# A change to a kernel

A Trainium2 kernel in Tile. Each change is traced through the code before it is run; then its result is given, and at the end why.

## The inputs

From the reference program:

~~~python
D_MODEL = 1024
BATCH = 1
SEQ = 512
DEPTH = 2
GRID_W = 64
CTX_LEN = 256
RET_HEADS = 4
RET_DK = 64
RET_DV = 128
RET_CHUNK = 128
RET_QK_W = RET_HEADS * RET_DK
RET_V_W = RET_HEADS * RET_DV
NA_HEADS = 8
NA_DH = 64
NA_KH = 8
NA_KW = 16
NA_W = NA_HEADS * NA_DH
MLA_HEADS = 8
MLA_Q_RANK = 256
MLA_KV_RANK = 256
MLA_NOPE = 64
MLA_ROPE = 32
MLA_DV = 64
MLA_V_W = MLA_HEADS * MLA_DV
D_FF = 4 * D_MODEL
ROPE_BASE = 10000.0
Q_BLOCK = 128
EPS = 1e-5
DEEPNORM_ALPHA = (2 * DEPTH) ** 0.25
DEEPNORM_BETA = (8 * DEPTH) ** -0.25
IN_SPLITS = (RET_QK_W, RET_QK_W, RET_V_W, RET_V_W, RET_V_W, NA_W, NA_W, NA_W,
             MLA_Q_RANK, MLA_KV_RANK, MLA_ROPE, D_MODEL, D_MODEL, D_MODEL)
IN_WIDTH = sum(IN_SPLITS)
kernel_name = 'hybrid_retention_natten_mla_dit_block'
_drawn_inputs = setup_inputs
def setup_inputs(seed: int = 0) -> dict:
    key = jax.random.key(seed)
    ks = jax.random.split(key, 24)
    f32 = jnp.float32
    L = DEPTH
    D = D_MODEL
    def nrm(k, shape, s):
        return s * jax.random.normal(k, shape, f32)
    base_decay = -(5.0 + jnp.arange(RET_HEADS, dtype=f32)) * float(np.log(2.0))
    return {
        'x': nrm(ks[0], (BATCH, SEQ, D), 1.0),
        'c': nrm(ks[1], (BATCH, D), 1.0),
        'ctx': nrm(ks[2], (BATCH, CTX_LEN, D), 1.0),
        'c_ctx': nrm(ks[3], (D,), 1.0),
        'w_ada': nrm(ks[4], (L, D, 6 * D), 0.5 * D ** -0.5),
        'b_ada': nrm(ks[5], (L, 6 * D), 0.01),
        'w_in': nrm(ks[6], (L, D, IN_WIDTH), D ** -0.5),
        'ret_log_decay': base_decay + nrm(ks[7], (L, 2, RET_HEADS), 0.1),
        'ret_gn_gain': 1.0 + nrm(ks[8], (L, RET_V_W), 0.02),
        'na_rpb': nrm(ks[9], (L, NA_HEADS, 2 * NA_KH - 1, 2 * NA_KW - 1), 0.1),
        'mla_q_norm': 1.0 + nrm(ks[10], (L, MLA_Q_RANK), 0.02),
        'mla_w_qup': nrm(ks[11], (L, MLA_Q_RANK, MLA_HEADS * (MLA_NOPE + MLA_ROPE)), MLA_Q_RANK ** -0.5),
        'mla_kv_norm': 1.0 + nrm(ks[12], (L, MLA_KV_RANK), 0.02),
        'mla_w_kvup': nrm(ks[13], (L, MLA_KV_RANK, MLA_HEADS * (MLA_NOPE + MLA_DV)), MLA_KV_RANK ** -0.5),
        'w_branch_ret': nrm(ks[14], (L, RET_V_W, D), DEEPNORM_BETA * RET_V_W ** -0.5),
        'w_branch_na': nrm(ks[15], (L, NA_W, D), DEEPNORM_BETA * NA_W ** -0.5),
        'w_branch_mla': nrm(ks[16], (L, MLA_V_W, D), DEEPNORM_BETA * MLA_V_W ** -0.5),
        'w_out': nrm(ks[17], (L, D, D), DEEPNORM_BETA * D ** -0.5),
        'w_ff1': nrm(ks[18], (L, D, D_FF), D ** -0.5),
        'w_ff2': nrm(ks[19], (L, D_FF, D), DEEPNORM_BETA * D_FF ** -0.5),
        'ln_gain': 1.0 + nrm(ks[20], (L, 2, D), 0.02),
        'ln_bias': nrm(ks[21], (L, 2, D), 0.01),
    }
def setup_inputs(seed=0):
    import zlib
    import numpy as np
    out = dict(_drawn_inputs(seed))
    spreads = {}
    factors = {'ctx': 5.032,
     'c_ctx': 4.182,
     'b_ada': 6.997,
     'ret_log_decay': 26.352,
     'ret_gn_gain': 8.0,
     'na_rpb': 64.0,
     'mla_q_norm': 8.0,
     'mla_w_qup': 8.0,
     'mla_kv_norm': 8.0,
     'mla_w_kvup': 5.608,
     'w_branch_na': 5.199,
     'w_branch_mla': 5.796,
     'ln_bias': 2.685}
    for name, (base, spread) in spreads.items():
        noise = np.random.default_rng([zlib.crc32(name.encode()), seed]).standard_normal(out[name].shape)
        drawn = base * np.exp(spread * noise) if base else spread * noise
        out[name] = jnp.asarray(drawn.astype(out[name].dtype))
    for name, factor in factors.items():
        out[name] = (out[name] * factor).astype(out[name].dtype)
    return out
~~~

## The kernel

This version passes the check below. Parts that the changes do not touch are left out, as marked.

~~~python
import math
from contextlib import ExitStack
import concourse.bass as bass
import concourse.tile as tile
from concourse import mybir
from concourse._compat import with_exitstack
F32 = mybir.dt.float32
F32R = mybir.dt.float32r
BF16 = mybir.dt.bfloat16
AF = mybir.ActivationFunctionType
ALU = mybir.AluOpType
AX = mybir.AxisListType.X
PSUM = bass.MemoryType.PSUM
DEPTH = 2
D = 1024
KT = D // 128
NX = 512
NZ = 256
# ... lines 19 to 21 left out
NEG = -1.0e30
MLA_SCALE = 96.0 ** -0.5
N_DBL = 30
N_SGL = 13
N_PT = 2
N_FT = 3
N_W = 3
N_IDLE = (1, 5)
N_PIN = 39
KEPT = (2, 3, 4)
# ... lines 32 to 40 stand in the diff
class Units:
    def __init__(self):
        self.index = {}
        self.blocks = []
    def add(self, key, block):
        self.index[key] = len(self.blocks)
        self.blocks.append(block)
OFF = {}
_o = 0
for _n, _w in (("rq", 256), ("rk", 256), ("rv", 512), ("gf", 512), ("gb", 512), ("nq", 512), ("nk", 512),
# ... lines 51 to 53 left out
def unit_index():
    keys = []
    for l in range(DEPTH):
        keys += [(l, "ada", c) for c in range(48)]
# ... lines 58 to 69 left out
    return {k: i for i, k in enumerate(keys)}
def pack_weights(inp):
# ... lines 72 to 74 left out
    def fm(w):
        k = w.shape[0] // 128
        return w.reshape(k, 128, w.shape[1]).transpose(1, 0, 2).reshape(128, -1)
    swap = np.concatenate([np.arange(16, 32), np.arange(16)])
    for l in range(DEPTH):
# ... lines 80 to 82 left out
        for c in range(48):
            w = wa[:, 128 * c : 128 * c + 128]
            put(("ada", c), fm(w) if (l, c) in ADA_PE else w.T)
        for n, c in (("rq", 2), ("rk", 2), ("nq", 4), ("nk", 4), ("pq", 2), ("pkv", 2), ("g0", 8), ("g1", 8), ("g2", 8)):
            for i in range(c):
                s = OFF[n] + 128 * i
                put((n, i), fm(wi[:, s : s + 128]))
        kr = wi[:, OFF["pkr"] : OFF["pkr"] + 32]
        put(("pkr", 0), fm(np.concatenate([kr, kr[:, swap], kr, kr[:, swap]], axis=1)))
        for n in ("rv", "gf", "gb", "nv"):
            for i in range(2):
                s = OFF[n] + 256 * i
                for j in range(2):
                    put((n, i, j), fm(wi[512 * j : 512 * j + 512, s : s + 256]))
# ... lines 97 to 101 left out
        kn = kv[:, :, :64].reshape(256, 512)
        put(("kup", 0), kn.reshape(2, 128, 4, 128).transpose(1, 2, 0, 3).reshape(128, -1))
        for i in range(2):
            put(("vup", i), fm(kv[:, 4 * i : 4 * i + 4, 64:].reshape(256, 256)))
        for b, n in enumerate(("w_branch_ret", "w_branch_na", "w_branch_mla")):
# ... lines 107 to 109 left out
        for i in range(8):
            put(("out", i), fm(inp["w_out"][l][:, 128 * i : 128 * i + 128]))
        for j in range(8):
            for i in range(4):
                s = 512 * j + 128 * i
                put(("ff1", j, i), fm(inp["w_ff1"][l][:, s : s + 128]))
# ... lines 116 to 135 left out
def pack_bias(rpb):
    import numpy as np
    out = np.full((DEPTH, 8, 2, 128, 2, 256), NEG, np.float32)
    for b in range(4):
        qc, qr = np.divmod(np.arange(128), 8)
        kc, kr = np.divmod(np.arange(256), 8)
# ... lines 142 to 144 left out
        dr = kr[None] - qr[:, None] + 7
# ... lines 146 to 178 left out
class Fill:
    def __init__(self):
        self.urgent = []
        self.jobs = []
        self.credit = 0.0
        self.after = None
    def step(self):
        for queue in (self.urgent, self.jobs):
            while queue:
                c = next(queue[0], None)
                if c is not None:
                    if self.after:
                        self.after(c)
                    return c
                queue.pop(0)
        return None
    def feed(self, want):
        self.credit += want
        while self.credit > 0:
            c = self.step()
# ... lines 199 to 202 left out
    def finish(self, gen):
        if gen in self.urgent:
            self.urgent.remove(gen)
        for _ in gen:
            pass
    def rest(self):
        while self.step() is not None:
            pass
class Pending:
# ... lines 212 to 214 left out
    def add(self, gen):
        self.queue.append(gen)
    def step(self):
        for queue in (self.queue, self.late):
            while queue:
                if next(queue[0], "end") != "end":
                    return
                queue.pop(0)
# ... lines 223 to 225 left out
    def rest(self):
        while self.queue or self.late:
            self.step()
def cost(columns):
    return columns / 2400.0
@with_exitstack
def block_kernel(ctx, tc, xT, zT, cond, wu, sp, bias, tab, out):
    nc = tc.nc
    IDX = unit_index()
    const = ctx.enter_context(tc.tile_pool(name="const", bufs=1))
    dbls = ctx.enter_context(tc.tile_pool(name="dbls", bufs=N_DBL))
    sgls = ctx.enter_context(tc.tile_pool(name="sgls", bufs=N_SGL))
    pts_ = ctx.enter_context(tc.tile_pool(name="pts", bufs=N_PT))
    fts = ctx.enter_context(tc.tile_pool(name="fts", bufs=N_FT))
    wraw = ctx.enter_context(tc.tile_pool(name="wraw", bufs=3))
    graw = ctx.enter_context(tc.tile_pool(name="graw", bufs=1))
    wsp = ctx.enter_context(tc.tile_pool(name="wsp", bufs=N_W))
    small = ctx.enter_context(tc.tile_pool(name="small", bufs=4))
    dram = ctx.enter_context(tc.tile_pool(name="dram", bufs=1, space=bass.MemoryType.DRAM))
    ps_d = ctx.enter_context(tc.tile_pool(name="ps_d", bufs=3, space=PSUM))
# ... lines 246 to 249 left out
    def nm(s):
        count[0] += 1
        return f"{s}_{count[0]}"
    def dbl(s="d"):
        return dbls.tile([128, 1024], F32, tag="dbl", name=nm(s))
    def sgl(s="s"):
        return sgls.tile([128, 512], F32, tag="sgl", name=nm(s))
    def ft(s="f"):
        return fts.tile([128, 512], F32, tag="ft", name=nm(s))
    def bank_d():
        return ps_d.tile([128, 512], F32, tag="pd", name=nm("pd"))
# ... lines 261 to 265 left out
        return ps_s.tile([128, 512], F32, tag="pss", name=nm("pss"))
    def banks_s():
        return ps_s.tile([128, 1024], F32, tag="pss", name=nm("pss"))
# ... lines 269 to 277 left out
    fill, pend = Fill(), Pending()
    def hi_of(dst, src, scale=1.0):
        act.activation(R(dst), src, AF.Copy, scale=scale)
# ... lines 281 to 291 left out
    for l in range(DEPTH):
        t = const.tile([128, SP_N], F32, name=f"sp{l}")
        sync.dma_start(t, sp[l])
        spt.append(t)
# ... lines 296 to 301 left out
    dve.memset(ones, 1.0 / D)
    def load(*key, spare=False):
        raw = dbl("wraw") if spare else wraw.tile([128, 1024], F32, tag="wraw", name=nm("wraw"))
        fetch_in(raw, wu[IDX[key]])
        return raw
    def weight(*key, own=False, spare=False):
        raw = load(*key, spare=spare)
        if own:
            w = (dbl("w"), dbl("w"))
        else:
            t = wsp.tile([128, 2, 1024], F32, tag="wsp", name=nm("wsp"))
            w = (t[:, 0], t[:, 1])
        hi_of(w[0], raw)
        lo_of(w[1], raw, w[0])
        return w
    def mm3(ps, a, b, start, stop):
        pe.matmul(ps, R(a[0]), R(b[0]), start=start, stop=False)
        pe.matmul(ps, R(a[0]), R(b[1]), start=False, stop=False)
        pe.matmul(ps, R(a[1]), R(b[0]), start=False, stop=stop)
    def cut(pair, cols):
        return (pair[0][:, cols], pair[1][:, cols])
    def fm(ps, w, off, h, ks, nk):
        for k in ks:
            o = off + 128 * k
            mm3(ps, cut(w, slice(o, o + 128)), h[k], k == 0, k == nk - 1)
    def fm_groups(w, off, groups, nk):
        r = []
        for h, n in groups:
            p = bank_d()[:, :n]
            fm(p, w, off, h, range(nk), nk)
            r.append(p)
# ... lines 333 to 338 left out
    silu = [dram.tile([1, D], F32, name=f"silu{i}") for i in range(2)]
    def cond_tiles():
        ts = [pts_.tile([128, 1536], F32, tag="pt", name=nm("cond")) for _ in range(2)]
        return [t[:, :D] for t in ts] + [ts[0][:, D:].bitcast(BF16)]
    def conditioning(banks):
        v = v_cond
        h = sgl("silu")[:, :16].rearrange("p (t k) -> p t k", t=2)
        act.activation(h, v, AF.Tanh, scale=0.5)
        dve.scalar_tensor_tensor(v, h, 1.0, v, ALU.add, ALU.mult)
        cs = cond_tiles()
        for t in range(2):
            for i in range(2):
                ps = banks()
                spread(ps, 0, v[:, t, 4 * i : 4 * i + 4], 512)
                dst = cs[t][:, 512 * i : 512 * i + 512]
# ... lines 354 to 357 left out
        return v, cs
# ... lines 359 to 368 left out
    def conditioning_again():
        cs = cond_tiles()
        for t in range(2):
            sync.dma_start(cs[t], silu[t].partition_broadcast(128))
        return cs
    def modulation(l, c, raw, cs, pinned=False):
        nt = 2 if c < 16 or l < DEPTH - 1 else 1
        for t in range(nt):
            i = dve.tensor_tensor_reduce(cs[2], raw, cs[t], 0.5, spt[l][:, SP_BADA + c : SP_BADA + c + 1], ALU.mult, ALU.add, mods[l][:, c, t : t + 1])
            if pinned:
                tc.keep_in_program_order(i)
        adjust(mods[l][:, c, :nt], c)
    class Paced:
        def __init__(self, gen):
            self.gen, self.credit, self.done = gen, 0.0, 0
        def advance(self):
            self.done += 1
            return next(self.gen, "end") != "end"
        def step(self, rate):
            self.credit += rate
            while self.credit >= 1.0:
                self.credit -= 1.0
                self.advance()
        def until(self, n):
            while self.done < n and self.advance():
                pass
        def rest(self):
            while self.advance():
                pass
    def modulations(units, cs, roomy):
        def fetch(i):
            if i < len(units):
                t = dbl("ada") if i < roomy else graw.tile([128, 1024], F32, tag="graw", name=nm("graw"))
                sync.dma_start(t, wu[IDX[units[i][0], "ada", units[i][1]]])
                raws.append(t)
        units, raws = list(units), []
        fetch(0)
        if roomy:
            fetch(1)
        yield
        for i, u in enumerate(units):
            modulation(*u, raws[i], cs, True)
# ... lines 411 to 416 stand in the diff
        return [t[:, i * n : (i + 1) * n] for i in range(t.shape[-1] // n)]
    def new_operand(n, nk):
        if n == 512:
            return [tuple(halves(dbl("op"), 512)) for _ in range(nk)]
        if nk == 1:
            return [tuple(halves(sgl("op"), 256))]
        r = []
        for _ in range(nk // 2):
            a = halves(dbl("op"), 256)
            r += [(a[0], a[1]), (a[2], a[3])]
        return r
    def new_tiles(n, nk):
        r = []
        while len(r) < nk:
            r += halves(dbl("t"), n)
# ... lines 432 to 435 left out
    def affine_split(pair, src, scale, shift, eng, by_act=False):
        t = sgl("mh")[:, : src.shape[-1]]
        if by_act:
            act.activation(t, src, AF.Identity, scale=scale, bias=shift)
        else:
            dve.tensor_scalar(t, src, scale, shift, op0=ALU.mult, op1=ALU.add)
        act.activation(R(pair[0]), src, AF.Identity, scale=scale, bias=shift)
# ... lines 443 to 454 left out
    def soft(p, src, nmax, scale):
        s = tiny(2)
        act.activation(p, src, AF.Exp, bias=nmax, scale=scale, accum_out=s[:, 0:1])
# ... lines 458 to 492 left out
    def stacked(dst, src, scale, view, mixed):
        xs, lows = dst
        for o, x in enumerate(xs):
            r, q = (slice(0, 64), slice(64, 128))[:: 1 - 2 * o]
            hi_of(view(x)[r], src[r], scale)
            lo = x[q] if mixed else lows[o][r]
            dve.scalar_tensor_tensor(R(view(lo)), src[r], scale, view(x)[r], ALU.mult, ALU.subtract)
# ... lines 500 to 502 left out
    def stacked_scores(ps, mixed, cols, plain, pcols):
        for n, t in enumerate(plain):
# ... lines 505 to 527 left out
    def pipeline(items, lags, want, tick=None):
        n = len(items)
        for t in range(n + lags[-1]):
            for s, lag in enumerate(lags):
                if 0 <= t - lag < n:
                    items[t - lag][s]()
                fill.feed(want / len(lags))
            if tick:
                tick(t)
    def token_sums(cols):
        ps = bank_o()
        for terms, c in cols:
            for i, t in enumerate(terms):
# ... lines 541 to 545 left out
    class Normed:
        def __init__(self, l, gain, n, banks):
            self.g = [spt[l][:, gain + i : gain + i + 1] for i in range(2)]
            self.n = n
            self.raw = [sgl("pr")[:, :n] for _ in range(2)]
            self.sq = [sgl("sq")[:, :n] for _ in range(2)]
# ... lines 552 to 554 left out
        def sums(self):
            nt = self.n // 128
            ss = token_sums([([q[:, 128 * i : 128 * i + 128] for q in self.sq], i) for i in range(nt)])
            self.rs = tiny(nt)
            dve.tensor_scalar(self.rs, ss[:, :nt], D / 256.0, EPS, op0=ALU.mult, op1=ALU.add)
            pool.tensor_tensor(self.rs, self.rs, half[:, 0:1].broadcast_to([128, nt]), op=ALU.pow)
        def result(self):
            ps = bank_d()[:, : self.n]
            spread(ps, 0, self.rs, self.n)
            o = new_operand(self.n, 2)
            for i in range(2):
# ... lines 566 to 572 stand in the diff
        ys = [[dram.tile([128, n], F32, name=f"my{l}_{i}_{n}") for i in range(4)] for n in ((NX, NZ) if need else (NX,))]
        res.extend(ys)
        krd = [dram.tile([32, 1024], F32, name=f"kr{l}_{i}") for i in range(2)]
        lhss = tok_tiles(kn[0], NX) + tok_tiles(kn[1], NZ)
        state = {}
        def prep_rope():
            krx, krz = new_operand(NX, 1)[0], new_operand(NZ, 1)[0]
            ps, pz = kr or fm_groups(weight(l, "pkr", 0), 0, [(hx, NX), (hz, NZ)], KT)
            t = sgl("kr")
# ... lines 582 to 591 left out
        def fetch_values(hg):
            t = state["vw"] = sgl("vw")
            fetch_in(t, wu[IDX[l, "vup", hg]][:, :512])
        def prep_values(hg):
            vup = halves(dbl("vw"), 512)
            split_into(vup, state["vw"])
            vs = new_tiles(512, 6)
            for i0 in range(0, 6, 2):
                ps = bank_d()
# ... lines 601 to 605 left out
                yield cost(12 * 256)
            state["v", hg] = vs
        def fetch_pair(pair):
            t = state["w", pair] = graw.tile([128, 1024], F32, tag="graw", name=nm("wpair"))
            fetch_in(t[:, :512], wu[IDX[l, "qup", pair // 2]][:, 512 * (pair % 2) : 512 * (pair % 2) + 512])
            fetch_in(t[:, 512:768], wu[IDX[l, "kup", 0]][:, 256 * pair : 256 * pair + 256])
# ... lines 612 to 616 left out
        def prep_keys(pair):
            kup = split_weight(state["w", pair][:, 512:768])
            yield 0.0
            ts = [dbl("k") for _ in range(3)]
# ... lines 621 to 625 left out
            for src, dst2 in zip(fm_groups(kup, 0, [(kn[0], NX), (kn[1], NZ)], 2), (kx2, kz2)):
# ... lines 627 to 633 left out
            yield cost(6 * 768)
        def prep_query(head):
# ... lines 636 to 638 left out
            yield 0.0
            pq = fm_groups(qup, 0, [(qn[0], NX)] + ([(qn[1], NZ)] if need else []), 2)
# ... lines 641 to 648 left out
            if need:
                qz = new_operand(NZ, 1)[0]
                t = sgl("qz")[:, :NZ]
                act.activation(t[0:96], pq[1][0:96], AF.Copy, scale=MLA_SCALE)
# ... lines 653 to 655 left out
            yield cost(6 * (768 if need else 512))
# ... lines 657 to 659 left out
        jobs = {}
        def begin(head):
            for g in jobs.pop(head):
                fill.finish(g)
        def queue_next(head):
            if head == 7:
                ahead()
# ... lines 667 to 670 left out
            jobs.setdefault(head + 1, []).extend(new)
            fill.urgent.extend(new)
# ... lines 673 to 680 left out
        def x_item(head, i):
            st = {}
            pair, odd = head // 2, head % 2
            def s0():
# ... lines 685 to 693 left out
                p = st["p"] = dbl("p")[:, :768]
# ... lines 695 to 721 left out
        jobs[0] = [prep_keys(0), prep_query(0)]
        prep_rope()
        for g in jobs[0]:
            next(g)
        fill.feed(want)
        for _ in prep_values(0):
            pass
        fill.feed(want)
        for g in jobs[0]:
            fill.finish(g)
        fill.feed(want)
        items = []
        for head in range(8):
            items += [x_item(head, i) for i in range(4)] + ([z_item(head)] if need else [])
        def tick(t):
            if t == len(items) // 2 - 4:
                fetch_values(1)
# ... lines 739 to 744 stand in the diff
            self.l, self.hx, self.hz, self.need = l, hx, hz, need
            self.ys = [[dram.tile([128, n], F32, name=f"ny{l}_{i}_{n}") for i in range(4)]
                       for n in ((NX, NZ) if need else (NX,))]
            res.extend(self.ys)
            self.state = {}
            self.jobs = {}
        def values(self, hg):
            l = self.l
            lhss = tok_tiles(self.hx, NX) + tok_tiles(self.hz, NZ)
            wv = [weight(l, "nv", hg, j) for j in range(2)]
            vd = dram.tile([NX, 512], F32, name=f"vd{l}_{hg}")
            vz = new_tiles(512, 2)
            for i0 in range(0, 6, 2):
                ps = bank_d()
# ... lines 759 to 766 left out
                yield cost(48 * 256)
# ... lines 768 to 772 left out
        def project(self, name, pair, scale, zneed):
            w = weight(self.l, name, pair)
            query = name == "nq"
            ps = fm_groups(w, 0, [(self.hx, NX)] + ([(self.hz, NZ)] if zneed else []), KT)
            x = halves(dbl("nop"), 512)
            xl = None if query else halves(dbl("nlo"), 512)
            stacked((x, xl), ps[0].rearrange("p (r c) -> p c r", c=GW), scale, lambda t: t.rearrange("p (c r) -> p c r", c=GW), query)
            z = zl = None
            if zneed:
                z = halves(sgl("nop"), 256)
                zl = None if query else halves(sgl("nlo"), 256)
                stacked((z, zl), ps[1], scale, lambda t: t, query)
            self.state[name, pair] = ((x, xl), (z, zl))
            yield cost(24 * (768 if zneed else 512))
        def scores(self, ps, q, qcols, k, kcols, o):
            stacked_scores(ps, q[0][o], qcols, (k[0][o], k[1][o]), kcols)
        def pair_jobs(self, pair):
            return [self.project("nk", pair, 1.0, True), self.project("nq", pair, 0.125, self.need)]
        def start(self):
            t = graw.tile([128, 1024], F32, tag="graw", name=nm("zbias"))
# ... lines 793 to 795 left out
            self.jobs[0] = [self.values(0)] + self.pair_jobs(0)
            fill.urgent.extend(self.jobs[0])
        def begin(self, pair):
            for g in self.jobs.pop(pair):
                fill.finish(g)
# ... lines 801 to 806 left out
        def queue_next(self, pair, ahead):
            if pair < 3:
                self.jobs[pair + 1] = self.pair_jobs(pair + 1) + ([self.values(1)] if pair == 1 else [])
                fill.urgent.extend(self.jobs[pair + 1])
            if pair == NA_AHEAD:
                ahead()
        def x_item(self, pair, o, b, ahead):
# ... lines 814 to 818 left out
            def s0():
# ... lines 820 to 826 left out
                qx, _ = state["nq", pair]
# ... lines 828 to 836 left out
                if o == 0 and b == 0:
                    self.queue_next(pair, ahead)
            def s1():
                st["pt"] = transposed(st["p"], 4)
            def s2():
# ... lines 842 to 846 left out
                ops, tx = state["o"], state["tx"]
                j = b % 2
                vts = [vx[keys[0]][:, vc], vx[keys[1]][:, vc], vz[0][:, vc], vz[1][:, vc]]
                weighted(ops[:, 256 * j : 256 * j + 256], vts, st["pt"])
                if j:
                    gather_o(tx[:, 128 * b - 128 : 128 * b + 128].rearrange("p (b q) -> p b q", q=128), ops, 2)
# ... lines 853 to 878 left out
        def run(self, want, ahead):
            items = []
            for head in range(8):
                items += [self.x_item(head // 2, head % 2, b, ahead) for b in range(4)]
                if self.need:
                    items.append(self.z_item(head // 2, head % 2))
            pipeline(items, (0, 1, 3), want)
    def ret_gates(l, hx, hz, need, store):
        tiles = (tok_tiles(hx, NX) + tok_tiles(hz, NZ))[: 6 if need else 4]
        for p2 in range(2):
            for i in range(len(tiles)):
                store[p2, i] = [dram.tile([128, 256], F32, name=f"gd{l}_{p2}_{i}_{dr}") for dr in range(2)]
        for p2 in range(2):
            for dr, name in enumerate(("gf", "gb")):
                wg = [weight(l, name, p2, j) for j in range(2)]
                for i, lhs in enumerate(tiles):
                    p = bank_d()[:, :256]
                    token_major(p, lhs, wg, 4, KT)
                    g = ft("gt")[:, :256]
                    act.activation(g, p, AF.Tanh, scale=0.5)
                    dve.scalar_tensor_tensor(g, g, 1.0, p, ALU.add, ALU.mult)
                    sync.dma_start(store[p2, i][dr], g)
                    yield cost(24 * 256)
    class Retention:
        def __init__(self, l, hx, hz, need, gates, res):
            self.l, self.hx, self.hz, self.need, self.gates = l, hx, hz, need, gates
            self.ys = [[dram.tile([128, n], F32, name=f"ry{l}_{i}_{n}") for i in range(2)] + [None, None]
                       for n in ((NX, NZ) if need else (NX,))]
            res.extend(self.ys)
# ... lines 908 to 936 left out
        def prep(self, p2):
            l, need, lg = self.l, self.need, self.lg
            hx, hz = self.hx, self.hz
            tiles = tok_tiles(hx, NX) + tok_tiles(hz, NZ)
            cs = dbl("rot")
# ... lines 942 to 953 left out
            def rotated(name, scale, zneed, mixed):
                w = weight(l, name, p2)
                ps = fm_groups(w, 0, [(hx, NX)] + ([(hz, NZ)] if zneed else []), KT)
                a, b = sgl("ra"), sgl("rb")
                act.activation(a, ps[0], AF.Copy, scale=scale)
# ... lines 959 to 966 left out
                if zneed:
                    az = sgl("rz")[:, :NZ]
                    act.activation(az, ps[1], AF.Copy, scale=scale)
# ... lines 970 to 972 left out
            yield cost(24 * 768)
            wv = [weight(l, "rv", p2, j) for j in range(2)]
            vs = new_tiles(512, 6)
            def values(i):
                ps = bank_d()
# ... lines 978 to 982 left out
                return cost(48 * 256)
            yield values(0)
            kt = new_tiles(512, 6)
            for src, i0 in ((k32, 0), (kz32, 4)):
                nt = src.shape[-1] // 128
                ps = bank_d()
# ... lines 989 to 998 left out
                yield cost(512)
            gm = new_tiles(512, 2)
            for o in range(2):
                for dr in range(2):
                    c = 4 * dr + 2 * p2 + o
                    act.activation(gm[o][:, 256 * dr : 256 * dr + 256], dist[:, 256 * dr : 256 * dr + 256], AF.Exp, scale=lg[:, c : c + 1])
# ... lines 1005 to 1007 left out
            for dr in range(2):
                act.activation(qd[:, 256 * dr : 256 * dr + 256], qp[:, 256 * dr : 256 * dr + 256], AF.Exp, scale=self.lq[:, p2, dr : dr + 1])
            qx, qz, q32, _ = rotated("rq", 1.0, need, False)
            yield cost(24 * (768 if need else 512))
            for i in (2, 4):
                yield values(i)
            kvt = new_tiles(256, 3)
            kvs = []
            for c in range(3):
                ps = bank_d()
# ... lines 1018 to 1028 left out
                kvs.append(s)
                yield cost(8 * 256)
# ... lines 1031 to 1035 left out
            sts = [halves(dbl("st"), 512) for _ in range(2)]
# ... lines 1037 to 1045 left out
            for o in range(2):
# ... lines 1047 to 1051 left out
                x = halves(dbl("op"), 512)
# ... lines 1053 to 1056 left out
                qc.append(x)
            self.state[p2] = (qx, qz, kx, kz, vs, gm, sts, qc)
        def item(self, p2, o, c):
# ... lines 1060 to 1062 left out
            def s0():
# ... lines 1064 to 1066 left out
                for ct in range(2):
                    for dr in range(2):
                        sync.dma_start(gt[:, ct, dr], self.gates[p2, 2 * c + ct][dr][:, 128 * o : 128 * o + 128])
# ... lines 1070 to 1072 left out
                t, u = dbl("pf")[:, :768], dbl("pf")[:, :768]
# ... lines 1074 to 1081 left out
            def s1():
                qx, qz, kx, kz, vs, gm, sts, qc = self.state[p2]
                prob = st["p"]
                ops = [bank_t().rearrange("p (c h v) -> p c h v", c=2, h=2) for _ in range(2)]
                for ct in range(2):
                    for dr in range(2):
# ... lines 1088 to 1095 left out
                        if c < 2:
                            sv = sts[0 if (c == 0) == (dr == 0) else 1][dr]
                            mms.append((qc[o][dr][:, c0 + 128 * ct : c0 + 128 * ct + 128], sv[:, 256 * o : 256 * o + 256]))
                        for n, (a, b) in enumerate(mms):
                            pe.matmul(ops[dr][:, ct], R(a), R(b), start=n == 0, stop=n == len(mms) - 1)
                ov = st["ov"] = sgl("ro").rearrange("p (c t v) -> p c t v", c=2, t=2)
                for dr in range(2):
                    act.activation(ov[:, :, dr], ops[dr][:, :, 0], AF.Copy)
                    dve.tensor_tensor(ov[:, :, dr], ops[dr][:, :, 1], ov[:, :, dr], op=ALU.add)
# ... lines 1105 to 1117 left out
            def s2():
# ... lines 1119 to 1122 left out
                if c == 0:
                    self.state["y"] = [sgl("ry")[:, :n] for n in ((NX, NZ) if self.need else (NX,))]
                y = self.state["y"]
                dst = y[0][:, c0 : c0 + 256] if c < 2 else y[1]
                dve.tensor_scalar(dst, ps, spt[self.l][:, SP_GN + h : SP_GN + h + 1], 0.5, op0=ALU.mult, op1=ALU.mult)
                if c == (2 if self.need else 1):
                    for g in range(len(self.ys)):
                        if p2 == 0:
                            sync.dma_start(self.ys[g][h], y[g])
                        else:
                            self.ys[g][h] = y[g]
            return s0, s1, s2
# ... lines 1135 to 1145 stand in the diff
                    ps = bank_d()[:, :n]
                    fm(ps, w, 0, h, range(KT), KT)
                    t = ft("gate")[:, :n]
                    act.activation(t, ps, AF.Tanh, scale=0.5)
                    act.dma_start(store[b, f][g], t)
                    yield cost(24 * n)
    def branch_operands(sizes, y, ks, held=False):
        ops = [new_operand(n, len(ks)) for n in sizes]
        for i, k in enumerate(ks):
            for g, n in enumerate(sizes):
                t = y[g][k]
                if not held:
                    t = sgl("yb")[:, :n]
# ... lines 1159 to 1172 stand in the diff
        ops = [[o[g] for o in ops] for g in range(len(sizes))]
        for i, (f, g, n) in enumerate(tiles):
            if midway and i == len(tiles) // 2:
                midway()
            if f % 2 == 0 and g == 0:
                w = weight(l, "br", b, f // 2)
                if final and f == 0:
                    for ff, gg, nn in tiles[: 2 * len(sizes)]:
                        ps = (bank_d() if gg == 0 else bank_t())[:, :nn]
                        fm(ps, w, 512 * ff, ops[gg], range(3), 4)
                        early.append(ps)
            t = ahead
            if i + 1 < len(tiles):
                ahead = fetch(*tiles[i + 1])
            if early:
                ps = early.pop(0)
                fm(ps, w, 512 * (f % 2), ops[g], [3], 4)
            else:
                ps = bank_d()[:, :n]
                fm(ps, w, 512 * (f % 2), ops[g], range(4), 4)
            a = total[g][f]
            if fresh:
                dve.scalar_tensor_tensor(a, t, 1.0, ps, ALU.add, ALU.mult)
            else:
                s = sgl("ms")[:, :n]
                dve.scalar_tensor_tensor(s, t, 1.0, ps, ALU.add, ALU.mult)
# ... lines 1199 to 1205 stand in the diff
            self.s, self.q = sgl("lns")[:, :n], sgl("lnq")[:, :n]
            self.first = None
        def add(self, f, u):
            if f == 0:
                act.activation(self.q, u, AF.Square)
                self.first = u
                return
            t = sgl("lnt")[:, : self.n]
            act.activation(t, u, AF.Square)
            dve.tensor_tensor(self.q, self.q, t, op=ALU.add)
            dve.tensor_tensor(self.s, self.first if f == 1 else self.s, u, op=ALU.add)
    def layer_norm(l, which, tok, us, st, dst, lm, kind, ready):
        n, nt = st.n, st.n // 128
        yield
# ... lines 1220 to 1237 left out
        yield
# ... lines 1239 to 1243 left out
        for f in range(KT):
# ... lines 1245 to 1249 left out
            if dst is None:
                act.activation(u, u, AF.Identity, scale=gain[:, f : f + 1], bias=shift[:, f : f + 1])
                ready(f)
            if f % 2:
                yield
        def finish():
            for f in range(KT):
                tc.keep_in_program_order(act.activation(us[f], us[f], AF.Identity, scale=gain[:, f : f + 1], bias=shift[:, f : f + 1]))
                ready(f)
                yield
        if dst is not None and ready:
            pend.late.append(finish())
    NAMES = (("pkv", 0), ("pkv", 1), ("pq", 0), ("pq", 1))
    def first_weights(l, which, **kw):
        return [weight(l, *NAMES[i], own=i >= 2, **kw) for i in which]
    def outer(banks, ws, h, k):
        for ps, w in zip(banks, ws):
            fm(ps, w, 0, h, [k], KT)
    xd = [dram.tile([128, NX], F32, name=f"xd{f}") for f in range(KT)]
    def opening():
        idle = dbl("idle")
        dve.memset(idle, 0.0)
        ps = bank_o()
        def busy(n, t):
            for _ in range(n):
                pe.matmul(ps, idle[:, :128], t[:, :512], start=True, stop=True)
        busy(N_IDLE[0], idle)
        hx, hz = new_operand(NX, KT), new_operand(NZ, KT)
        v, cs = conditioning(bank_t)
        busy(N_IDLE[1], idle)
        bx = [bank_d(), bank_d(), bank_t(), bank_t()]
        bz = [bank_s()[:, :256], bank_s()[:, :256], bank_d()[:, :256]]
        def inputs(k):
            for kind in (1, 0):
                raw = dbl("ada")
                fetch_in(raw, wu[IDX[0, "ada", 8 * kind + k]])
                if kind:
                    modulation_pe(bank_o()[:, :2], 0, 8 * kind + k, raw, v)
                else:
                    modulation(0, k, raw, cs)
# ... lines 1290 to 1293 left out
        tiles = inputs(0)
        ws = first_weights(0, (0, 1), spare=True)
        ws += first_weights(0, (2, 3), spare=True)
        for k in range(KT):
            ahead = inputs(k + 1) if k + 1 < KT else None
            for h, t, tok in ((hx[k], tiles[0], 0), (hz[k], tiles[1], 1)):
                affine_split(h, t, mod(0, 1, k, tok), mod(0, 0, k, tok), dve)
            tiles = ahead
            if k > 0:
                outer(bx, ws, hx, k - 1)
                outer(bz, ws, hz, k - 1)
        outer(bx, ws, hx, KT - 1)
        outer(bz, ws, hz, KT - 1)
        for t in range(2):
            tc.keep_in_program_order(sync.dma_start(silu[t], cs[t][0:1]))
        return hx, hz, ws, bx, bz
    hx = hz = None
    start = None
    score_banks(2)
    for l in range(DEPTH):
        need = l < DEPTH - 1
        want = WANT[l]
        if l == 0:
            hx, hz, ws, bx, bz = opening()
            groups = [(hx, NX), (hz, NZ)]
# ... lines 1319 to 1321 left out
            b3 = bs3 = bank_s()[:, :256]
            fm(b3, ws[3], 0, hz, range(KT), KT)
            kn, kr = [kx_.result(), kz_.result()], None
            qx_ = Normed(0, SP_QN, NX, bx[2:])
            qx_.sums()
            qz_ = Normed(0, SP_QN, NZ, [bz[2], b3])
            qz_.sums()
        else:
            groups = [(hx, NX)]
            kn, qx_, qz_, kr = start
# ... lines 1332 to 1344 stand in the diff
        fill.finish(preps[0])
# ... lines 1346 to 1352 stand in the diff
            fill.after = lambda c: later.step(c * ADA_GATES)
        fill.rest()
        sizes = [n for _, n in groups]
        total = []
        fill.after = None
        ops = [branch_operands(sizes, y_mla, range(4)), [], []]
        fill.jobs.append(branch(l, 2, sizes, ops[0], g_mix, total, None, lambda: ops[1].extend(branch_operands(sizes, y_na, range(4)))))
        fill.jobs.append(branch(l, 1, sizes, ops[1], g_mix, total, None, lambda: ops[2].extend(branch_operands(sizes, y_ret, range(2)))))
        ret.run(1, want[3])
        fill.rest()
        ops[2] += branch_operands(sizes, y_ret, range(2, 4), True)
        yop = [new_operand(n, KT) for n in sizes]
        if need:
            bufs = [(1, NZ), (0, NX)]
            rounds = [(0, slice(0, NZ)), (1, slice(0, NX))]
        else:
            bufs = [(0, NX)]
            rounds = [(0, slice(0, 256)), (0, slice(256, 512))]
        us = [new_tiles(n, KT) for _, n in bufs]
# ... lines 1372 to 1378 stand in the diff
        h2 = [new_operand(n, KT) for _, n in bufs]
        def nothing(f):
            pass
        kept = {}
        def out_weight(f):
            if f in kept:
                return kept.pop(f)
            w = weight(l, "out", f, own=not need and r == 0 and f in KEPT)
# ... lines 1387 to 1393 stand in the diff
            yy = [cut(p, cols) for p in yop[b]]
            uu = [u[:, cols] for u in us[b]]
            st = Stats(n)
            def finish(f, ps):
                dve.scalar_tensor_tensor(uu[f], ps, mod(l, 2, f, tok), uu[f], ALU.mult, ALU.add)
                st.add(f, uu[f])
            f0 = 0
            if r == 0:
                early = [(out_weight(f), bank_d()[:, :n]) for f in range(3)]
                for w, ps in early:
                    fm(ps, w, 0, yy, range(KT - 1), KT)
                for f, (w, ps) in enumerate(early):
                    fm(ps, w, 0, yy, [KT - 1], KT)
                    finish(f, ps)
                f0 = 3
            for f in range(f0, KT):
                w = out_weight(f)
# ... lines 1411 to 1417 stand in the diff
            hx, hz = None, None
            h_next = [None, None]
        for j in range(8):
            apart = j in (0, 7)
            for rnd in [[r] for r in rounds] if apart else [[(b, slice(0, n)) for b, (_, n) in enumerate(bufs)]]:
                ns = [c.stop - c.start for _, c in rnd]
                hid = [new_operand(n, 4) for n in ns]
                hs = [([cut(p, c) for p in h2[b]], n) for (b, c), n in zip(rnd, ns)]
                for i in range(4):
                    w = weight(l, "ff1", j, i)
                    for g, ps in enumerate(fm_groups(w, 0, hs, KT)):
# ... lines 1429 to 1432 left out
                    later.step(0.0 if apart else ADA_MLP)
                    pend.step()
# ... lines 1435 to 1449 left out
                for i in range(4):
                    w = weight(l, "ff2", j, i)
                    if i == 0:
                        banks = []
                        for jj in range(2):
                            for g, n in enumerate(ns):
                                ps = (bank_d() if g == len(ns) - 1 else bank_t())[:, :n]
                                fm(ps, w, 512 * jj, hid[g], range(3), 4)
                                banks.append((g, jj, ps))
                        for g, jj, ps in banks:
                            fm(ps, w, 512 * jj, hid[g], [3], 4)
                            evacuate(g, jj, ps)
                    else:
                        for jj in range(2):
                            for g, n in enumerate(ns):
                                ps = bank_d()[:, :n]
                                fm(ps, w, 512 * jj, hid[g], range(4), 4)
                                evacuate(g, 2 * i + jj, ps)
                    later.step(0.0 if apart else ADA_MLP)
                    pend.step()
                if j == 5:
                    pend.rest()
                if j == 6:
                    later.rest()
                if last:
# ... lines 1475 to 1478 left out
                    if need:
                        h_next[tok] = new_operand(n, KT)
                    if tok == 0:
                        def ready(f, cols=cols, aa=aa):
                            sync.dma_start(xd[f] if need else out[128 * f : 128 * f + 128, cols], aa[f])
                    ln = layer_norm(l, 1, tok, aa, stats, h_next[tok] if need else None, l + 1, 0, ready)
                    pend.add(ln)
        if need:
            hx, hz = h_next
            pend.step()
            ws = first_weights(l + 1, range(4)) + [weight(l + 1, "pkr", 0, own=True)]
            bz = [bank_d()[:, :NZ] for _ in range(2)]
            fm(bz[0], ws[0], 0, hz, range(KT), KT)
            pend.step()
            fm(bz[1], ws[1], 0, hz, range(KT), KT)
            kz_ = Normed(l + 1, SP_KN, NZ, bz)
            pend.urgent()
            krz = bank_d()[:, :NZ]
            fm(krz, ws[4], 0, hz, range(KT), KT)
# ... lines 1498 to 1500 left out
            bx = [bank_d(), bank_d(), bank_t(), bank_t(), bank_d()]
            for k in range(KT):
                outer(bx, ws, hx, k)
# ... lines 1504 to 1509 left out
            pend.rest()
        else:
            pend.rest()
def kernel(**inputs):
# ... lines 1514 to 1516 left out
    inp = {k: np.ascontiguousarray(v) for k, v in inputs.items()}
    arrays = {
# ... lines 1519 to 1521 left out
        "wu": pack_weights(inp),
# ... lines 1523 to 1527 left out
    aps = {k: nc.dram_tensor(k, v.shape, mybir.dt.from_np(v.dtype), kind="ExternalInput").ap() for k, v in arrays.items()}
    o = nc.dram_tensor("outT", (D, NX), F32, kind="ExternalOutput").ap()
    with tile.TileContext(nc) as tc:
        block_kernel(tc, aps["xT"], aps["zT"], aps["cond"], aps["wu"], aps["sp"], aps["bias"], aps["tab"], o)
    r = run_bass_kernel_spmd(nc, [arrays], core_ids=[0])
    return np.ascontiguousarray(r.results[0]["outT"].T)[None]
~~~

## The check

Each version is built for the chip and then run in the instruction-level simulator with its race detector on. The run must end, and the outputs must be finite and agree with the reference within bounds. A version can fail by a data race, a semaphore race, a deadlock, NaN or inf, wrong values, a read of memory that it has not written, or a refusal by the build. The simulator fills memory that was never written with NaN and refuses most reads of bytes that still belong to an earlier tile. Tile gives a tile its slot at its first write; tiles of one tag take their slots in the order in which the code first writes them, while other ready work may be reordered; a deadlock over slots is found when the kernel is built. The race detector takes semaphore waits and drains, with what follows from them, as order. Queue order serves between TensorE's matmuls and transposes, except in the row-tile case below; on another engine it does not order a compute instruction's write after an earlier compute instruction's read, whatever the distance. It also counts as data races, when nothing orders them, two engines on one PSUM bank and 32-partition quadrant, reads included; two matmuls from different row tiles of one tiling mode into one bank and quadrant; and two Pool instructions in which different Q7 cores both read or both write the same 16 partitions, the cores being counted from each operand's start partition. A wait on an engine's compute instruction covers its earlier compute instructions. Most reads of SBUF or PSUM bytes last written under another tensor's name are refused, padding included.

## Change 1, to the kernel above

~~~diff
--- before.py
+++ after.py
@@ -32,9 +32,10 @@
 WANT = ((4.0, 2.5, 6.0, 8.0), (4.0, 2.5, 6.0, 8.0))
 RET_LAGS = ((0, 1, 3), (0, 1, 2))
 NA_AHEAD = 2
+ADA_EARLY = range(16, 24)
 ROOMY = 24
 ADA_GATES = 0.3
-ADA_BRANCH = 0.05
+ADA_BRANCH = 0.1
 ADA_OUT = 0.3
 ADA_MLP = 1.1
 ADA_PE = [(0, c) for c in range(8, 16)]
@@ -411,6 +412,22 @@
             if len(raws) < i + 2 or i + 2 < roomy:
                 fetch(len(raws))
             yield
+    def modulations_early(units):
+        cs = [dbl("silu") for _ in range(2)] + [dbl("prod").bitcast(BF16)[:, :D]]
+        for t in range(2):
+            sync.dma_start(cs[t], silu[t].partition_broadcast(128))
+        raws = []
+        def fetch(i):
+            t = dbl("ada")
+            sync.dma_start(t, wu[IDX[units[i][0], "ada", units[i][1]]])
+            raws.append(t)
+        fetch(0)
+        yield
+        for i, u in enumerate(units):
+            if i + 1 < len(units):
+                fetch(i + 1)
+            modulation(*u, raws[i], cs, True)
+            yield
     def mod(l, kind, f, tok):
         return mods[l][:, 8 * kind + f, tok : tok + 1]
     def halves(t, n):
@@ -566,7 +583,7 @@
                 dve.scalar_tensor_tensor(self.raw[i], self.raw[i], self.g[i], ps, ALU.mult, ALU.mult)
                 split_into(o[i], self.raw[i])
             return o
-    def mla(l, hx, hz, need, qn, kn, kr, res, want, ahead):
+    def mla(l, hx, hz, need, qn, kn, kr, res, want, ahead, beside=None):
         qtab, ktab = sgl("qtab"), sgl("ktab")
         sync.dma_start(qtab, tab[2])
         sync.dma_start(ktab, tab[3])
@@ -739,6 +756,8 @@
             if t == len(items) // 2 + 1:
                 for _ in prep_values(1):
                     pass
+            if beside and t > len(items) // 2 + 2 and t % 2:
+                beside.advance()
         pipeline(items, (0, 1, 2), want, tick)
     class Natten:
         def __init__(self, l, hx, hz, need, res):
@@ -1135,11 +1154,11 @@
         def run(self, p2, want):
             items = [self.item(p2, o, c) for o in range(2) for c in range(3 if self.need else 2)]
             pipeline(items, RET_LAGS[p2], want)
-    def gate_tiles(l, groups, store):
-        for b in range(3):
+    def gate_tiles(l, groups, store, branches):
+        for b in branches:
             for f in range(KT):
                 store[b, f] = [dram.tile([128, n], F32, name=f"gg{l}_{b}_{f}_{n}") for _, n in groups]
-        for b in (2, 1, 0):
+        for b in branches:
             for f in range(KT):
                 w = weight(l, f"g{b}", f)
                 for g, (h, n) in enumerate(groups):
@@ -1159,14 +1178,22 @@
                     sync.dma_start(t, y[g][k])
                 split_into(ops[g][i], t)
         return list(zip(*ops))
-    def branch(l, b, sizes, ops, gates, total, final, midway=None):
+    def branch(l, b, sizes, ops, gates, total, final, midway=None, groups=None):
         fresh = not total
         if fresh:
             total.extend(new_tiles(n, KT) for n in sizes)
         tiles = [(f, g, n) for f in range(KT) for g, n in enumerate(sizes)]
+        wg = []
         def fetch(f, g, n):
             t = ft("gl")[:, :n]
-            sync.dma_start(t, gates[b, f][g])
+            if not groups:
+                sync.dma_start(t, gates[b, f][g])
+                return t
+            if g == 0:
+                wg[:] = [weight(l, f"g{b}", f)]
+            ps = bank_d()[:, :n]
+            fm(ps, wg[0], 0, groups[g][0], range(KT), KT)
+            act.activation(t, ps, AF.Tanh, scale=0.5)
             return t
         ahead = fetch(*tiles[0])
         early = []
@@ -1199,7 +1226,7 @@
                 dve.tensor_tensor(a, a, s, op=ALU.add)
                 if final:
                     split_into(final[g][f], a)
-            yield cost(12 * n)
+            yield cost((36 if groups else 12) * n)
     class Stats:
         def __init__(self, n):
             self.n = n
@@ -1332,13 +1359,16 @@
         g_ret, g_mix = {}, {}
         y_ret, y_na, y_mla = [], [], []
         fill.jobs.append(ret_gates(l, hx, hz, need, g_ret))
-        fill.jobs.append(gate_tiles(l, groups, g_mix))
+        fill.jobs.append(gate_tiles(l, groups, g_mix, (2, 1) if l == 0 else (2, 1, 0)))
         fill.feed(want[0])
         qn = [qx_.result()] + ([qz_.result()] if need else [])
         na = Natten(l, hx, hz, need, y_na)
         ret = Retention(l, hx, hz, need, g_ret, y_ret)
         score_banks(1)
-        mla(l, hx, hz, need, qn, kn, kr, y_mla, want[0], na.start)
+        beside = Paced(modulations_early([(0, c) for c in ADA_EARLY])) if l == 0 else None
+        mla(l, hx, hz, need, qn, kn, kr, y_mla, want[0], na.start, beside)
+        if beside:
+            beside.rest()
         score_banks(2)
         preps = [ret.prep(0), ret.prep(1)]
         na.run(want[1], lambda: fill.urgent.append(preps[0]))
@@ -1346,7 +1376,7 @@
         fill.urgent.append(preps[1])
         later = Paced(iter(()))
         if l == 0:
-            later = Paced(modulations([(0, c) for c in range(16, 48)] + [(1, c) for c in range(48)], conditioning_again(), ROOMY))
+            later = Paced(modulations([(0, c) for c in range(16, 48) if c not in ADA_EARLY] + [(1, c) for c in range(48)], conditioning_again(), ROOMY - len(ADA_EARLY)))
         ret.run(0, want[2])
         fill.finish(preps[1])
         if l == 0:
@@ -1372,7 +1402,7 @@
         for (tok, n), u in zip(bufs, us):
             for f in range(KT):
                 sync.dma_start(u[f], ((zT if tok else xT)[128 * f : 128 * f + 128, :]) if l == 0 else xd[f])
-        for c in branch(l, 0, sizes, ops[2], g_mix, total, yop):
+        for c in branch(l, 0, sizes, ops[2], g_mix, total, yop, groups=groups if l == 0 else None):
             later.step(c * ADA_BRANCH)
         if need:
             yop = yop[::-1]
@@ -1387,7 +1417,7 @@
             if not need and r == 0 and f in KEPT:
                 kept[f] = w
             return w
-        later.until(1 + 8)
+        later.until(1 + 8 - len(ADA_EARLY))
         for r, (b, cols) in enumerate(rounds):
             tok = bufs[b][0]
             n = cols.stop - cols.start
@@ -1411,7 +1441,7 @@
                 finish(f, fm_groups(w, 0, [(yy, n)], KT)[0])
                 later.step(ADA_OUT)
                 pend.step()
-            later.until(1 + 24)
+            later.until(1 + 24 - len(ADA_EARLY))
             pend.add(layer_norm(l, 0, tok, uu, st, [cut(p, cols) for p in h2[b]], l, 3, nothing))
         acc = [new_tiles(n, KT) for _, n in bufs]
         if need:
~~~

### Trace

1. The hunks, in order.
- Constants: `ADA_EARLY = range(16, 24)`, and `ADA_BRANCH` goes from 0.05 to 0.1.
- Constants aside, `modulations_early`: two `dbl` tiles hold the conditioning and a third the product, one `dbl` per weight unit, with DMAs from `silu` and `wu` and writes into `mods[0]`, columns 16 to 23.
- `mla` takes `beside`, and its `tick` advances it.
- `gate_tiles` takes its branches. Layer 0 now stores only (2, 1).
- `branch` takes `groups`. It then forms gates itself, using tag `wsp`, a `pd` bank, `ft` and ACT. The yielded cost changes.
- The caller creates and drains `beside`. `later` skips the early units and has `ROOMY - 8 = 16`.
- The last `branch` call gets `groups` in layer 0. Both `until` counts drop by 8.

2. Constants and counts. `modulations` yields once and then once per unit. Before the change, `until(1 + 8)` covered units 16 to 23 and `until(1 + 24)` covered 16 to 39. Now the early list covers 16 to 23, `until(1)` takes only the opening yield, and `until(17)` covers 24 to 39. `mod(l, 2, f, tok)` reads columns 16 to 23, which `beside.rest()` has completed. Every column is still written before it is read. The cost constants alter pacing only.

3. `modulations_early` data. Does it read `silu` before it is written? `opening` issues `sync.dma_start(silu[t], cs[t][0:1])` earlier in the code under that DRAM tile's name, and the generator first runs inside `mla`. Tile tracks that dependency. `raws[i]` is filled by a DMA before `modulation` reads it. `cs[2]` is a BF16 view of a float32 `dbl`, used as the elementwise result of a VectorE instruction in SBUF, the same form as in `cond_tiles`. The data are sound.

4. `beside` pacing in `mla`. Layer 0 has 8 × 5 = 40 items, so `t` runs 0 to 41 with the last lag of 2. The tick fires for odd t above 22: 23, 25, up to 41, which makes ten advances. The generator has nine yields plus its end, so it finishes at 41, and `rest()` then closes at once.

5. `dbl` slots during `mla`. `N_DBL` is 30. `hx` is `new_operand(512, 8)`, 8 slots; `hz` is `new_operand(256, 8)`, 4; `kn` and `qn` take 3 each; the values take 3. The keys take 3 per pair, with two pairs alive while the next is prepared. The early generator adds 3 plus up to 2 weight tiles, and probability tiles add up to 2. When pair 3 is prepared at head 5, `kn` has its last reads. Whether those precede the first key write depends on lines 621 to 625, which are left out, and the query's tiles are also left out. The total is near 30 and cannot be settled from the printed lines, so no fault is claimed here.

6. Gates of branches 2 and 1. `gate_tiles(..., (2, 1))` writes `store[2, f]` and `store[1, f]`. The two `branch` calls queued for b = 2 and b = 1 have `groups=None` and read exactly those. The b = 0 call in layer 0 does not touch `gates`. Layer 1 passes (2, 1, 0) and `groups=None`, so its three are present.

7. Gate work inside `branch`. For g = 0, `wg[:]` takes a new weight; g = 1 reuses it. `fetch` for the next tile runs after `w = weight(l, "br", 0, f // 2)`. At f = 0 and 1 the live `wsp` weights are the `br` weight and one or two gate weights, at most 3, equal to `N_W`. The PSUM tile is 512 float32 columns at most, one bank, and ACT reads it before `scalar_tensor_tensor` consumes `t`. During the early section three or four `ps` are open, with `bank_d` for g = 0 and `bank_t` for g = 1, so two `pd` banks are held of three and the third serves the gate. That closes.

8. What does the new call keep alive? `fm(ps, wg[0], 0, groups[g][0], range(KT), KT)` reads `hx` and `hz` in every trip up to the fetch for f = 7. Before the change the last readers of those tiles were the fill jobs, drained by `fill.rest()` ahead of this branch, so their 12 slots were free. Now they are held through almost all of the last branch of layer 0.

9. Count the other `dbl` holders when that branch first writes `yop`.
- `total`: `new_tiles(512, 8)` gives 4 and `new_tiles(256, 8)` gives 2, so 6. The earlier branches wrote them; this one adds into them.
- `ops[2]`: `branch_operands(sizes, y_ret, ...)` is called for ks of two and two, each 2 + 1, so 6. All four operands are read at every f.
- `us`: 4 + 2 = 6, first written by the `sync.dma_start(u[f], ...)` loop that stands before the branch, and read only after the branch, from the later `finish` on.
- `hx` and `hz`: 8 + 4 = 12.

The sum is 30, all of `N_DBL`. Without `hx` and `hz` the sum is 18, and the 12 slots of `yop` bring the sum to 30.

10. First trip by hand: f = 0, g = 0, n = 512. The code fetches the next gate, runs the matmuls, adds into `total[0][0]`, then `split_into(final[g][f], a)` with `final` = `yop`. That is the first write of `yop[0][0]`, a new `dbl` and the 31st.

Can any holder have been released? `total[0][0]` shares its slot with `total[0][1]`, which is needed at f = 1. `ops[2]` is needed up to f = 7. `us` is needed after the branch. `hx[0]` is read by the gates of f = 1 to 7, each fetched after this write in code. None ends earlier.

Could other ready work break it? The gates of f = 1 for g = 0 could run ahead, but each trip's gate also needs an `ft` buffer (`N_FT` = 3) and a weight, which return only as later products run. Products of f = 1 to 7 feed later `yop` writes; those writes, not the products, follow the first in tag order. In code, the last reads of `hx` all stand behind this first write. Weight tiles of `later` in `dbl` only raise the count.

11. Weighing. Step 5 is a tight place that the printed lines leave open, and it would be of the same kind. Step 10 is read off printed lines: 30 slots held by tiles whose last reads come later in code, while a 31st first write stands in front of those reads. The forecast is a deadlock over `dbl` slots, found when the kernel is built. No race, wrong value or unwritten read appeared in the other places.

Verdict before the run: it deadlocks (chance of passing: 6 in 100).

### Result

The version deadlocked.

~~~text
DeadlockException: Deadlock detected!
Tile graw_1822_10452 (needed by I-10453, InstDMACopy from kernel.py::403) is waiting for a slot of tag 'graw' of pool 'graw' (bufs=1); all of that tag's slots are held by graw_1816_10413.
Tile op_1434_8159 (needed by I-8188, InstActivation from kernel.py::281) is waiting for a slot of tag 'dbl' of pool 'dbls' (bufs=30); all of that tag's slots are held by ada_1427_8122, ada_1430_8154, op_10_132, op_11_133, op_1280_7130, op_12_134, op_1334_7446, op_1335_7447, op_1389_7833, op_1391_7841, op_13_135, op_1431_8156, op_1432_8157, op_1433_8158, op_1435_8160, op_1436_8161, op_14_136, op_15_137, op_4_126, op_5_127, op_6_128, op_7_129, op_8_130, op_9_131, st_1386_7816, st_1387_7817, t_1299_7216, t_1300_7217, t_1301_7218, t_1326_7371.
Tile wsp_1536_8627 (needed by I-8628, InstActivation from kernel.py::281) is waiting for a slot of tag 'wsp' of pool 'wsp' (bufs=3); all of that tag's slots are held by wsp_1459_8226, wsp_1475_8317, wsp_1511_8488.
Tile gl_1464_8261 (needed by I-8262, InstDMACopy from kernel.py::1190) is waiting for a slot of tag 'ft' of pool 'fts' (bufs=3); all of that tag's slots are held by gl_1457_8222, gl_1460_8229, gl_1462_8245.
Tile wraw_1615_9047 (needed by I-9048, InstDMACopy from kernel.py::286) is waiting for a slot of tag 'wraw' of pool 'wraw' (bufs=3); all of that tag's slots are held by wraw_1535_8625, wraw_1558_8758, wraw_1585_8903.
Tile pd_1473_8301 (needed by I-8302, InstMatmult from kernel.py::319) is waiting for a slot of tag 'pd' of pool 'ps_d' (bufs=3); all of that tag's slots are held by pd_1461_8231, pd_1463_8247, pd_1465_8263.
Tile pss_1552_8739 (needed by I-8740, InstMatmult from kernel.py::522) is waiting for a slot of tag 'pss' of pool 'ps_s_796' (bufs=2); all of that tag's slots are held by pss_1489_8415, pss_1530_8608.
If the tiles on a line above must be live at the same time, raise bufs= for their tag or give some of them another tag.
  line 1560, in kernel: with tile.TileContext(nc) as tc:
~~~

## Why change 1 failed

Another version passed the same check. Against the failing version (the hunks that bear on the fault; 2 others are left out):

~~~diff
--- before.py
+++ after.py
@@ -1154,11 +1153,11 @@
         def run(self, p2, want):
             items = [self.item(p2, o, c) for o in range(2) for c in range(3 if self.need else 2)]
             pipeline(items, RET_LAGS[p2], want)
-    def gate_tiles(l, groups, store, branches):
-        for b in branches:
+    def gate_tiles(l, groups, store):
+        for b in range(3):
             for f in range(KT):
                 store[b, f] = [dram.tile([128, n], F32, name=f"gg{l}_{b}_{f}_{n}") for _, n in groups]
-        for b in branches:
+        for b in (2, 1, 0):
             for f in range(KT):
                 w = weight(l, f"g{b}", f)
                 for g, (h, n) in enumerate(groups):
@@ -1178,22 +1177,14 @@
                     sync.dma_start(t, y[g][k])
                 split_into(ops[g][i], t)
         return list(zip(*ops))
-    def branch(l, b, sizes, ops, gates, total, final, midway=None, groups=None):
+    def branch(l, b, sizes, ops, gates, total, final, midway=None):
         fresh = not total
         if fresh:
             total.extend(new_tiles(n, KT) for n in sizes)
         tiles = [(f, g, n) for f in range(KT) for g, n in enumerate(sizes)]
-        wg = []
         def fetch(f, g, n):
             t = ft("gl")[:, :n]
-            if not groups:
-                sync.dma_start(t, gates[b, f][g])
-                return t
-            if g == 0:
-                wg[:] = [weight(l, f"g{b}", f)]
-            ps = bank_d()[:, :n]
-            fm(ps, wg[0], 0, groups[g][0], range(KT), KT)
-            act.activation(t, ps, AF.Tanh, scale=0.5)
+            sync.dma_start(t, gates[b, f][g])
             return t
         ahead = fetch(*tiles[0])
         early = []
@@ -1359,7 +1350,7 @@
         g_ret, g_mix = {}, {}
         y_ret, y_na, y_mla = [], [], []
         fill.jobs.append(ret_gates(l, hx, hz, need, g_ret))
-        fill.jobs.append(gate_tiles(l, groups, g_mix, (2, 1) if l == 0 else (2, 1, 0)))
+        fill.jobs.append(gate_tiles(l, groups, g_mix))
         fill.feed(want[0])
         qn = [qx_.result()] + ([qz_.result()] if need else [])
         na = Natten(l, hx, hz, need, y_na)
@@ -1402,8 +1393,8 @@
         for (tok, n), u in zip(bufs, us):
             for f in range(KT):
                 sync.dma_start(u[f], ((zT if tok else xT)[128 * f : 128 * f + 128, :]) if l == 0 else xd[f])
-        for c in branch(l, 0, sizes, ops[2], g_mix, total, yop, groups=groups if l == 0 else None):
-            later.step(c * ADA_BRANCH)
+        for c in branch(l, 0, sizes, ops[2], g_mix, total, yop):
+            pass
         if need:
             yop = yop[::-1]
         h2 = [new_operand(n, KT) for _, n in bufs]
~~~

The change moves layer 0's branch-0 gates out of `gate_tiles` and into the last `branch` call, where `fm(ps, wg[0], 0, groups[g][0], range(KT), KT)` reads `hx` and `hz`. Their 12 `dbl` slots (op_4 to op_15) were released once the first `fill.rest()` had drained the gate jobs. Now they stay held past `ret.run(1, want[3])`.

The message lists all 30 holders: those 12; two `ada` tiles; five of six tiles op_1431 to op_1436, by their numbering the operands of `branch_operands(sizes, y_mla, range(4))`; and eleven that are likely `prep(1)`'s: two `st`, four `t`, op_1280, op_1334, op_1335, op_1389 and op_1391. op_1434, the missing sixth, waits.

Even without the `ada` tiles, 12 + 11 + 6 is 29, and the first item of `ret.run(1)` needs two `pf` tiles, making 31. `prep(1)`'s tiles end only with those items, and `hx` and `hz` only with the later gates. The `pd`, `ft` and `wsp` lines are likely consequences: branch 2's products wait to enter `total`. That one tag's first writes follow code order is the stated rule of the check.

The repair restores the (2, 1, 0) gate list, the stored-gate read and the plain call. This ends the long hold, a cure.

On a chip. The build stops while the instructions are being ordered, so no program exists and nothing reaches a chip.

The trace in hindsight. The forecast was right, and step 8 decided it: `hx` and `hz` stay live because the last branch reads them. The place was wrong.

Step 10 says the "first write of `yop[0][0]`" is "the 31st". The message stops earlier, at op_1434, among the operands of branch 2, with `prep(1)`'s tiles still held; `yop` is never reached. Steps 8 and 9 looked only at the last branch and missed that the hold also spans `ret.run(1)`. Their sum of 30 there is right.

Step 7's "three or four `ps`" is four: `tiles[: 2 * len(sizes)]` with two sizes.

Step 5 rested on left-out lines. Its doubt is settled: the passing version keeps `beside` in `mla` and builds.

To carry over. When a change moves a tile's last read later, recount that tag's slots at every stage the longer life now crosses, from the old last read onward, and not only at the stage that holds the new read.
